# A change to a kernel

A Trainium2 kernel in raw Bass. Each change is traced through the code before it is run; then its result is given, and at the end why.

## The inputs

From the reference program:

~~~python
D_MODEL = 1024
BATCH = 1
SEQ = 256
DEPTH = 2
N_META = 16
DN_HEADS = 4
DN_DK = 128
DN_DV = 128
DN_CONV = 5
DN_CHUNK = 64
DIFF_HEADS = 4
DIFF_D = 64
DIFF_DV = 2 * DIFF_D
MLA_HEADS = 4
MLA_NOPE = 128
MLA_ROPE = 64
MLA_DV = 128
MLA_Q_RANK = 256
MLA_KV_RANK = 128
ROPE_THETA = 10000.0
T5_BUCKETS = 32
T5_MAX_DIST = 128
Q_BLOCK = 128
D_MIX = DN_HEADS * DN_DV + DIFF_HEADS * DIFF_DV + MLA_HEADS * MLA_DV
IN_SPLITS = (
    DN_HEADS * DN_DK,
    DN_HEADS * DN_DK,
    DN_HEADS * DN_DV,
    DN_HEADS * DN_DV,
    2 * DN_HEADS,
    2 * DN_HEADS,
    2 * DIFF_HEADS * DIFF_D,
    2 * DIFF_HEADS * DIFF_D,
    DIFF_HEADS * DIFF_DV,
    MLA_Q_RANK,
    MLA_KV_RANK,
    MLA_ROPE,
)
IN_COLS = 2 * DN_HEADS * DN_DK + 2 * DN_HEADS * DN_DV + 4 * DN_HEADS + 4 * DIFF_HEADS * DIFF_D + DIFF_HEADS * DIFF_DV + MLA_Q_RANK + MLA_KV_RANK + MLA_ROPE
D_FF = 2816
N_EXPERTS = 8
TOP_K = 2
D_FF_EXPERT = 3584
RMS_EPS = 1e-6
~~~

The reference program's inputs, by name, type and shape:

~~~text
x: float32 [1, 256, 1024]
meta_tokens: float32 [16, 1024]
rel_bias_table: float32 [32, 4]
attn_norm_w: float32 [2, 1024]
w_in: float32 [2, 1024, 4048]
dn_conv_w: float32 [2, 5, 1536]
dn_a_log: float32 [2, 2, 4]
dn_dt_bias: float32 [2, 2, 4]
dn_norm_w: float32 [2, 128]
diff_q_norm_w: float32 [2, 64]
diff_k_norm_w: float32 [2, 64]
diff_lambda: float32 [2, 4, 64]
diff_subln_w: float32 [2, 128]
mla_q_lat_norm_w: float32 [2, 256]
mla_w_uq: float32 [2, 256, 768]
mla_kv_lat_norm_w: float32 [2, 128]
mla_w_ukv: float32 [2, 128, 1024]
mla_q_norm_w: float32 [2, 192]
mla_k_norm_w: float32 [2, 192]
w_out: float32 [2, 1536, 1024]
ffn_norm_w: float32 [2, 1024]
ffn_w_gate: float32 [1, 1024, 2816]
ffn_w_up: float32 [1, 1024, 2816]
ffn_w_down: float32 [1, 2816, 1024]
router_w: float32 [1, 1024, 8]
moe_w_gate: float32 [1, 8, 1024, 3584]
moe_w_up: float32 [1, 8, 1024, 3584]
moe_w_down: float32 [1, 8, 3584, 1024]
~~~

## The kernel

This version passes the check below. Parts that the changes do not touch are left out, as marked.

~~~python
import math
from contextlib import ExitStack
import numpy as np
import concourse.bass as bass
from concourse import mybir
F32 = mybir.dt.float32
F32R = mybir.dt.float32r
ALU = mybir.AluOpType
ACT = mybir.ActivationFunctionType
AX = mybir.AxisListType
P = 128
D = 1024
KT = D // P
SEQ = 256
META = 16
T = SEQ + META
DEPTH = 2
H = 4
TAPS = 5
CHUNK = 128
LEVELS = 7
MR = 64
QRANK, KVRANK = 256, 128
IN_COLS = 4048
COL_BA, COL_DF, COL_CQ, COL_KV, COL_KR = 2048, 2064, 3600, 3856, 3984
D_MIX = 1536
FF = 2816
FT = FF // P
NEXP = 8
FE = 3584
EPS = 1e-6
BUCKETS = 32
KEYS = [(0, 96), (96, 88), (184, 88)]
QUERIES = [KEYS, [(16, 128), (144, 128)]]
FIRST = [0, META]
SKEW = 184
SKEW_W = SKEW + T
C_ATT, C_FFN, C_CONV, C_DNN, C_SUB = 0, 8, 16, 76, 77
C_QL, C_KL, C_MQ, C_MQR, C_MK, C_MKR = 78, 80, 81, 82, 83, 84
C_DQ, C_DK, C_AL, C_DT, C_LAM = 85, 86, 87, 88, 89
NPAR = 93
M_ID, M_ONE, M_B64, M_B16, M_TRI, M_TRIM = 0, 1, 2, 3, 4, 6
M_LV = 7
NMAT = M_LV + 2 * LEVELS
EXP_LN = "natural_log_exp_and_others"
RAW_SLOTS = 6
FRONT = (2, 3, 6, 7)
SCATTER = (5, 6, 7, 0)
UNIT = 2048
PART = UNIT // 2
SPLITS = 4
def shape_constants():
# ... lines 53 to 70 left out
    rot[:, 0] = np.tile(np.cos(ang), (2, 1))
    rot[:, 1] = np.tile(np.sin(ang), (2, 1))
# ... lines 73 to 112 left out
    def __init__(self, sem, names):
        self.sem, self.names, self.turn = sem, {n: i + 1 for i, n in enumerate(names)}, -1
        self.order, self.n = list(names), 0
    def begin(self, layer):
        self.turn, self.n = layer, 0
    def mark(self, inst, *name):
        assert self.order[self.n] == name, (self.order[self.n], name)
        self.n += 1
        inst.then_inc(self.sem, 1)
    def wait(self, eng, layer, *name):
        eng.wait_ge(self.sem, layer * len(self.order) + self.names[name])
class Chain:
    def __init__(self, eng, sem):
        self.eng, self.sem, self.n = eng, sem, 0
    def __call__(self, inst):
        self.n += 1
        inst.then_inc(self.sem, 1)
        self.eng.wait_ge(self.sem, self.n)
def dn_orders():
# ... lines 132 to 148 left out
        dve += [("m_mask", n)]
        pe += [("m_x", n)]
        act += [("m_x", n)]
        pe += [("m_up", n)]
        dve += [("m_T", n)]
    pe += [("m_vnew",)]
    act += [("m_vnew",)]
    pe += [("m_out",), ("m_state",)]
    dve += [("m_out",), ("m_state",)]
    for s in range(2):
        dve += [("rows", s, d) for d in range(2)]
        pe += [("rows", s, d) for d in range(2)]
        dve += [(x, s, d) for d in range(2) for x in ("cols", "diff")]
        act += [(x, s, d) for d in range(2) for x in ("decay", "erow", "expcols")]
        dve += [("prod", s, d) for d in range(2)]
        for n in range(LEVELS):
            for d in range(2):
                dve += [("mask", s, n, d)]
                pe += [("x", s, n, d)]
                if n:
                    act += [("x", s, n, d)]
            for d in range(2):
                if n:
                    pe += [("up", s, n, d)]
                dve += [("T", s, n, d)]
        for x in ("ks", "vnew", "out"):
            pe += [(x, s, d) for d in range(2)]
        dve += [("r", s, d) for d in range(2)]
        act += [("vnew", s, d) for d in range(2)]
        dve += [("out", s, d) for d in range(2)]
        if s == 0:
            pe += [("state", s, d) for d in range(2)]
            dve += [("state", s, d) for d in range(2)]
    return pe, act, dve
def attention_orders(nq, extra_pe, extra_act, extra_dve):
    n = H * nq
    pe, act, dve = list(extra_pe), list(extra_act), list(extra_dve)
    for i in range(n + 2):
        if i < n:
            pe.append(("scores", i))
            dve.append(("max", i))
            act.append(("exp", i))
        if 1 <= i <= n:
            dve.append(("probs", i - 1))
            pe.append(("turn", i - 1))
            if i % nq == 0:
                h = i // nq - 1
                act.append(("turned", h))
                pe.append(("pv", h))
        if i >= 2 and (i - 1) % nq == 0:
            dve.append(("o", (i - 1) // nq - 1))
    return pe, act, dve
def program(nc, a, out):
    ctx = ExitStack()
    with ctx:
        def sem(name):
            return ctx.enter_context(nc.semaphore(name))
        at = [((nc.sbuf_base + 63) // 64) * 64]
        def sb(name, shape, dt=F32, offset=None):
            size = int(np.prod(shape[1:])) * 4
            if offset is None:
                offset = at[0]
                at[0] += (size + 31) // 32 * 32
                assert at[0] <= nc.sbuf_usable_end, (name, at[0])
            return nc.alloc_sbuf_tensor_at(name, list(shape), dt, offset=offset)
        raw = sb("raw", [P, RAW_SLOTS, UNIT])
        split_at = at[0]
# ... lines 216 to 236 left out
        def region(start):
            where = [start]
            def put(name, shape, dt=F32):
                size = (int(np.prod(shape[1:])) * 4 + 31) // 32 * 32
                t = nc.alloc_sbuf_tensor_at(name, list(shape), dt, offset=where[0])
                where[0] += size
                assert where[0] <= nc.sbuf_usable_end, (name, where[0])
                return t
            return put, where
        put, mark = region(work)
# ... lines 247 to 265 left out
        put, mark = region(y_at)
# ... lines 267 to 270 left out
        put, mark = region(u_at)
# ... lines 272 to 275 left out
        put, mark = region(split_at)
        batch = []
        for d in range(2):
            batch.append({x: put(f"dn_{x}{d}", [P, H, P]) for x in ("AT", "M", "T", "TT", "X", "PT", "Vb", "DT")})
        put, mark = region(y_at)
# ... lines 281 to 288 left out
        put, mark = region(y_at)
# ... lines 290 to 292 left out
        put, mark = region(split_at)
# ... lines 294 to 298 left out
        put, mark = region(qkv_at)
# ... lines 300 to 302 left out
        put, mark = region(u_at)
# ... lines 304 to 308 left out
        put, mark = region(work)
# ... lines 310 to 313 left out
        put, mark = region(work)
# ... lines 315 to 321 left out
        put, mark = region(work)
# ... lines 323 to 342 left out
        ps = ctx.enter_context(nc.psum_tensor("ps", [P, 8, 512], F32))
        scratch = nc.dram_tensor("bias_rows", (H, P, 544), F32, kind="Internal").ap()
# ... lines 345 to 359 left out
        dve_chain, act_chain = sem("dve_chain"), sem("act_chain")
# ... lines 361 to 363 left out
        for l in range(DEPTH):
# ... lines 365 to 367 left out
            o = attention_orders(
# ... lines 369 to 371 left out
                [("kr_w",), ("kr",)] + [("qrot", hh) for hh in range(H)])
            ml.append([Steps(sem(f"ml{l}_{e}"), x) for e, x in zip(("pe", "act", "dve"), o)])
        fr_pe = Steps(sem("fr_pe"), [("logits",)] + [("u", q) for q in range(4)] + [("h", q) for q in range(4)] + [("rank",)])
        fr_act = Steps(sem("fr_act"), [("u", q) for q in range(4)] + [("h", q) for q in range(4)] + [("gate_exp",)])
        fr_dve = Steps(sem("fr_dve"), [("logits",), ("top",)] + [("u", q) for q in range(4)] + [("mask",), ("slots",)])
        silu_done, eh_ready, turned, et_hi_ready, et_ready = (sem(x) for x in (
            "silu_done", "eh_ready", "turned", "et_hi_ready", "et_ready"))
        sel_ready, gathered, xe_hi_ready, xe_lo_ready = (sem(x) for x in ("sel_ready", "gathered", "xe_hi_ready", "xe_lo_ready"))
        crowd_ready, moe_done = sem("crowd_ready"), sem("moe_done")
        ecol_ready, gslot_ready = sem("ecol_ready"), sem("gslot_ready")
        sel_t_ready, ye_f_ready, ye_hi_ready, ye_ready, scattered, acc_added = (sem(x) for x in (
            "sel_t_ready", "ye_f_ready", "ye_hi_ready", "ye_ready", "scattered", "acc_added"))
        mat = lambda n: mats[:, n, :]
        ident = mat(M_ID)
        ones = mat(M_ONE)
        bc = lambda ap, axis, n: ap.unsqueeze(axis).to_broadcast(
            list(ap.shape[:axis]) + [n] + list(ap.shape[axis:]))
        heads = lambda ap: ap.rearrange("p (h n) -> p h n", h=H)
        units, groups = [], []
        def unit(nk, width, *pieces):
            units.append((nk, width, pieces))
            return len(units) - 1
        def group(consumer, members):
            groups.append((consumer, members, sum(1 for g in groups if g[0] == consumer) + 1))
            return len(groups) - 1
        w_in, w_out = a["w_in"], a["w_out"]
        plan = []
        for l in range(DEPTH):
            def cols_of(c0, n, l=l):
                return w_in[l, :, c0:c0 + n].rearrange("(k p) n -> p k n", p=P)
            ph = {"in": [], "out": [], "gate": [], "up": [], "down": []}
            for c0 in list(range(0, 2048, 256)) + [COL_CQ]:
                ph["in"].append(group("act", [unit(KT, 256, (0, cols_of(c0, 256)))]))
            ph["in"].append(group("act", [unit(
                KT, 256, (0, cols_of(COL_KV, P)), (P, cols_of(COL_KR, MR)),
                (P + 64, cols_of(COL_BA, 32)), (P + 96, cols_of(COL_BA + 8, 32)))]))
            for c0 in range(COL_DF, COL_CQ, 256):
                ph["in"].append(group("act", [unit(KT, 256, (0, cols_of(c0, 256)))]))
            for g in range(4):
                ph["out"].append(group("dve", [
# ... lines 412 to 425 left out
        NU = len(units)
# ... lines 427 to 430 left out
        def raw_view(u):
            nk, width, _ = units[u]
            return raw[:, u % RAW_SLOTS, 0:nk * width].rearrange("p (k n) -> p k n", k=nk)
        def half(u, i):
            nk, width, _ = units[u]
            k0 = i * ((nk + 1) // 2)
            k1 = nk if i else (nk + 1) // 2
            return 2 * u + i, k0, k1 - k0, raw[:, u % RAW_SLOTS, k0 * width:k1 * width]
        def w_view(tiles, u, i):
            n, _, nk, r = half(u, i)
            return tiles[n % SPLITS][:, 0:r.shape[1]].rearrange("p (k n) -> p k n", k=nk)
        EU = 42
        NPASS = 2
# ... lines 444 to 446 left out
            def load(n, slot, dst_k, src):
                sp.wait_ge(lo_ready, 2 * (n - RAW_SLOTS + 1))
                v = raw[:, slot, :].rearrange("p (k n) -> p k n", k=dst_k)
                sp.dma_start(v, src).then_inc(raw_full[slot], 16)
            def wide(w, e, c, half):
                v = a[w][0].rearrange("e (k p) (c n) -> e c p k n", p=P, n=512)
                return v[e, c, :, 4 * half:4 * half + 4, :]
            def tall(e, c, half):
                v = a["moe_w_down"][0].rearrange("e (c k p) n -> e c p k n", p=P, k=4)
                return v[e, c, :, 2 * half:2 * half + 2, :]
# ... lines 457 to 478 left out
        def _(sp):
            for u, (nk, width, pieces) in enumerate(units):
                if u >= RAW_SLOTS:
                    sp.wait_ge(lo_ready, 2 * (u - RAW_SLOTS + 1))
                v = raw_view(u)
                for c0, src in pieces:
                    sp.dma_start(v[:, :, c0:c0 + src.shape[2]], src).then_inc(raw_full[u % RAW_SLOTS], 16)
            moe_stream(sp)
            sp.wait_ge(moe_done, 1)
            sp.dma_start(out[0].rearrange("(t p) n -> p t n", p=P), acc[:, :, :]).then_inc(out_sent, 16)
            sp.wait_ge(out_sent, 16)
# ... lines 490 to 510 left out
        def _(act):
# ... lines 512 to 514 left out
            def hi_upto(u):
                while split[0] <= min(u, NU - 1):
                    n = split[0]
                    act.wait_ge(raw_full[n % RAW_SLOTS], raw_target[n])
                    for i in range(2):
                        q, _, _, r = half(n, i)
                        if q >= SPLITS:
                            act.wait_ge(half_used, q - SPLITS + 1)
                        nc.scalar.activation(w_hi[q % SPLITS][:, 0:r.shape[1]], r, ACT.Copy).then_inc(hi_ready, 1)
                    split[0] += 1
            def root(cs, scale, bias_col=61):
                k = stat[0]
                stat[0] += 1
                act.wait_ge(stat_filled, k + 1)
                if k >= 2:
                    act.wait_ge(rstd_used, k - 1)
                lt = rstd[:, k % 2, cs]
                nc.scalar.activation(lt, ps[:, 4 + k % 2, 0:cs.stop - cs.start], ACT.Ln,
                                     bias=cols[:, 60:61], scale=scale).then_inc(log_taken, 1)
                act.wait_ge(log_taken, k + 1)
                nc.scalar.activation(lt, lt, ACT.Exp, bias=cols[:, bias_col:bias_col + 1],
                                     scale=-0.5).then_inc(rstd_ready, 1)
            def hi_of_u(c0, src):
                for k in range(KT):
                    n_u[0] += 1
                    act.wait_ge(u32_ready, n_u[0])
                    nc.scalar.activation(u_hi[:, k, c0:T], src[:, k, c0:T], ACT.Copy).then_inc(uhi_ready, 1)
            def conv_silu(l, j):
                act.wait_ge(conv_done, 6 * l + j + 1)
                nc.scalar.activation(qkv[:, 2 * j:2 * j + 2, :], cacc[:, j % 2, :, :], ACT.Silu).then_inc(conv_act, 1)
            act.wait_ge(consts_in, 16 * 8)
            act.wait_ge(init_dve, 1)
            for l in range(DEPTH):
# ... lines 548 to 594 left out
                S = dn_act
                S.begin(l)
                dve_w = lambda *x: dn_dve.wait(act, l, *x)
                pe_w = lambda *x: dn_pe.wait(act, l, *x)
                act.wait_ge(evac["act"], groups[plan[l]["in"][9]][2])
                S.mark(nc.scalar.activation(e_beta[:, :], beta_t[:, :], ACT.Exp, scale=-1.0), "e_beta")
# ... lines 601 to 639 left out
                for name, i in S.order[1:]:
# ... lines 641 to 648 left out
                    else:
                        pe_s.wait(act, 0, "turn", nq * i + nq - 1)
                        if i >= 2:
                            pe_s.wait(act, 0, "pv", i - 2)
                        for t, (_, m) in enumerate(KEYS):
                            fin = nc.scalar.activation(pts[0:m, i % 2, t, c0:T], ps[0:m, 4 + t, c0:T], ACT.Copy)
# ... lines 655 to 672 left out
                for name, i in S.order[15:]:
                    if name == "exp":
                        m = qt[i % nq][1]
                        dve_s.wait(act, 0, "max", i)
                        if i >= 2:
                            dve_s.wait(act, 0, "probs", i - 2)
                        col = 32 + 4 * (i % 2)
                        S.mark(nc.scalar.activation(ss[0:m, i % 2, 0, :], ps[0:m, i % 4, 0:T], ACT.Exp, scale=sc,
                                                    bias=cols[0:m, col:col + 1], accum_out=cols[0:m, col + 2:col + 3]), name, i)
                    else:
                        pe_s.wait(act, 0, "turn", nq * i + nq - 1)
                        if i >= 2:
                            pe_s.wait(act, 0, "pv", i - 2)
                        for t, (_, m) in enumerate(KEYS):
                            fin = nc.scalar.activation(pts[0:m, i % 2, t, c0:T], ps[0:m, 4 + t, c0:T], ACT.Copy)
# ... lines 688 to 693 left out
                if l == 0:
                    hi_of_u(c0, u32)
                    for j, g in enumerate(plan[l]["gate"]):
# ... lines 697 to 699 left out
                        if j >= 2:
                            act.wait_ge(evac["dve"], groups[plan[l]["up"][j - 2]][2])
                        nc.scalar.activation(sg[:, j % 2, :, :], ps[:, 2 * (g % 2):2 * (g % 2) + 2, 0:T],
                                             ACT.Silu).then_inc(evac["act"], 1)
                    hi_upto(groups[plan[l]["down"][-1]][1][-1])
            S = fr_act
# ... lines 706 to 713 left out
            def hi(q0, j, m):
                slot = mslot(j // 2)
                if j % 2 == 0:
                    act.wait_ge(raw_full[slot], arrived[slot] + 16 * (m + 1))
                act.wait_ge(half_used, q0 + j - SPLITS + 1)
                nc.scalar.activation(w_hi[(2 * NU + j) % SPLITS][:, :], raw[:, slot, PART * (j % 2):PART * (j % 2) + PART],
                                     ACT.Copy).then_inc(hi_ready, 1)
            def silu(item, c, q_gate):
                act.wait_ge(half_used, q_gate + 1)
                act.wait_ge(eh_ready, 7 * item + c + 1)
                nc.scalar.activation(eg[:, :], ps[:, 0, :], ACT.Silu).then_inc(silu_done, 1)
            def et_high(item, c, q_down):
                act.wait_ge(turned, 7 * item + c + 1 + 1)
                act.wait_ge(half_used, q_down)
                nc.scalar.activation(et_hi[:, :, :], heads(ps[:, 2, :]), ACT.Copy).then_inc(et_hi_ready, 1)
            def experts(pas):
                with act.Fori(0, NEXP) as e:
# ... lines 731 to 762 left out
        def _(dve):
            V = nc.vector
# ... lines 765 to 770 left out
            def lo_upto(u):
                while split[0] <= min(u, NU - 1):
                    n = split[0]
                    for i in range(2):
                        q, _, _, r = half(n, i)
                        dve.wait_ge(hi_ready, q + 1)
                        V.tensor_tensor(w_lo[q % SPLITS][:, 0:r.shape[1]], r, w_hi[q % SPLITS][:, 0:r.shape[1]].bitcast(F32),
                                        ALU.subtract).then_inc(lo_ready, 1)
                    split[0] += 1
            used_n = [0]
            def squares(*tiles):
                for i, t in enumerate(tiles):
                    g = len(pieces)
                    if g >= 4:
                        dve.wait_ge(*pieces[g - 4])
                    V.tensor_tensor(sq[0:t.shape[0], g % 4, 0:t.shape[1]], t, t, ALU.mult).then_inc(squares_ready, 1)
                    if i < len(tiles) - 1:
                        used_n[0] += 1
                        pieces.append((squares_used, used_n[0]))
                    else:
                        jobs[0] += 1
                        pieces.append((stat_filled, jobs[0]))
            def factor(cs):
                k = applied[0]
                dve.wait_ge(rstd_ready, k + 1)
                applied[0] += 1
                return rstd[:, k % 2, cs]
            def norm_jobs(todo):
                for i, (tiles, _) in enumerate(todo):
                    squares(*tiles)
                    if i:
                        todo[i - 1][1]()
                todo[-1][1]()
            def model_norm(l, col, c0, dst):
                cs = slice(c0, T)
                squares(*[h[:, k, cs] for k in range(KT)])
                r = factor(cs)
                for k in range(KT):
                    V.scalar_tensor_tensor(dst[:, k, cs], h[:, k, cs], par[:, l, col + k:col + k + 1], r,
                                           ALU.mult, ALU.mult).then_inc(u32_ready, 1)
                V.memset(cols[:, 59:60], 0.0).then_inc(rstd_used, 1)
            def model_low(c0, src):
                for k in range(KT):
                    ulo[0] += 1
                    dve.wait_ge(uhi_ready, ulo[0])
                    i = V.tensor_tensor(u_lo[:, k, c0:T], src[:, k, c0:T], u_hi[:, k, c0:T].bitcast(F32), ALU.subtract)
                    i.then_inc(ulo_ready, 1)
# ... lines 818 to 822 left out
            dve.wait_ge(consts_in, 16 * 8)
            V.tensor_copy(table_b[:, :, :], bc(table[:, :], 2, P)).then_inc(init_dve, 1)
            for hh in range(H):
                dve.wait_ge(init_pe, hh + 1)
# ... lines 827 to 829 left out
            for l in range(DEPTH):
# ... lines 831 to 864 left out
                def unit_len(i):
                    def go():
                        r = factor(cs)
                        V.tensor_tensor(qkv[:, i, :], qkv[:, i, :], r, ALU.mult).then_inc(rstd_used, 1)
                    return go
                def weighted(parts):
                    def go():
                        r = factor(cs)
                        for dst, c in parts:
                            rows = dst.shape[0]
                            i = V.scalar_tensor_tensor(dst, dst, p_(c, rows), r[0:rows], ALU.mult, ALU.mult)
                        i.then_inc(rstd_used, 1)
                    return go
# ... lines 878 to 881 left out
                S = dn_dve
                S.begin(l)
                act_w = lambda *x: dn_act.wait(dve, l, *x)
                pe_w = lambda *x: dn_pe.wait(dve, l, *x)
                own = lambda *x: S.wait(dve, l, *x)
                link(V.tensor_scalar(a_t[:, :], a_t[:, :], p_(C_DT, 8), None, ALU.add))
                S.mark(V.scalar_tensor_tensor(x_abs[:, :], a_t[:, :], -1.0, a_t[:, :], ALU.mult, ALU.max), "abs")
# ... lines 889 to 909 left out
                V.tensor_scalar(mm_t["T"][:, :], mat(M_TRIM), g_m, None, ALU.mult)
                S.mark(V.tensor_scalar(mm_t["TT"][:, :], ident, b_m, None, ALU.mult), "m_rows")
# ... lines 912 to 917 left out
                X = {k: v[:, :] for k, v in mm_t.items()}
# ... lines 919 to 921 left out
                link(V.tensor_tensor(X["AT"], mt[:, 2, :], X["DT"], ALU.mult))
                link(V.tensor_tensor(X["AT"], X["AT"], ps[:, 7, P:2 * P], ALU.mult))
# ... lines 924 to 929 left out
                    S.mark(V.tensor_tensor(X["M"], X["AT"], mat(M_LV + n), ALU.mult), "m_mask", n)
# ... lines 931 to 933 left out
                        V.tensor_tensor(X["TT"], ident, X["M"], ALU.subtract)
                        S.mark(V.tensor_tensor(X["T"], ident, ps[:, 1, 0:P], ALU.subtract), "m_T", 0)
                    else:
                        pe_w("m_up", n)
                        V.tensor_tensor(X["TT"], X["TT"], ps[:, 2, 0:P], ALU.subtract)
                        S.mark(V.tensor_tensor(X["T"], X["T"], ps[:, 3, 0:P], ALU.subtract), "m_T", n)
# ... lines 940 to 946 left out
                for s in range(2):
                    tiles = [s, 1 - s]
                    tok = [slice(META + P * t, META + P * t + P) for t in tiles]
                    B = [{k: v[:, :, :] for k, v in batch[d].items()} for d in range(2)]
# ... lines 951 to 953 left out
                        V.tensor_tensor(B[d]["T"], bc(mat(M_TRI + d), 1, H), bc(gd[d], 2, P), ALU.mult)
                        S.mark(V.tensor_tensor(B[d]["TT"], bc(ident, 1, H), bc(bd[d], 2, P), ALU.mult), "rows", s, d)
                    for d in range(2):
                        c, b = 16 * d, 4 * d
                        pe_w("rows", s, d)
                        link(V.tensor_copy(cols[:, c:c + 4], ps[:, b + 2, 0:4]))
                        V.tensor_tensor(cols[:, c + 4:c + 8], ps[:, b + 2, 4:8], cols[:, c:c + 4], ALU.subtract)
                        S.mark(V.tensor_copy(cols[:, c + 8:c + 12], ps[:, b + 2, 4:8]), "cols", s, d)
                        for hh in range(H):
                            i = V.tensor_scalar(B[d]["DT"][:, hh], ps[:, b, P * hh:P * hh + P], cols[:, c + hh:c + hh + 1],
                                                0.0, ALU.subtract, ALU.min)
                        S.mark(i, "diff", s, d)
                    for d in range(2):
                        c, b, t = 16 * d, 4 * d, tiles[d]
                        act_w("expcols", s, d)
                        V.tensor_tensor(B[d]["QE"], qkv[:, 0:4, tok[d]], B[d]["QE"], ALU.mult)
                        V.tensor_tensor(B[d]["KW"], k_tok[:, t, :, :], bc(cols[:, c + 4:c + 8], 2, P), ALU.mult)
                        V.tensor_tensor(B[d]["Vb"], v_tok[:, t, :, :], bc(bd[d], 2, P), ALU.mult)
                        link(V.tensor_tensor(B[d]["DT"], B[d]["DT"], bc(mat(M_TRI + d), 1, H), ALU.mult))
                        V.tensor_tensor(B[d]["PT"], qk[:, t, :, :], B[d]["DT"], ALU.mult)
                        link(V.tensor_tensor(B[d]["AT"], kk[:, t, :, :], B[d]["DT"], ALU.mult))
                        V.scalar_tensor_tensor(cols[:, c + 12:c + 16], bd[d], -1.0, cols[:, c:c + 4], ALU.mult, ALU.mult)
                        S.mark(V.tensor_tensor(B[d]["AT"], B[d]["AT"], heads(ps[:, b + 1, :]), ALU.mult), "prod", s, d)
                    for n in range(LEVELS):
                        for d in range(2):
                            if n:
                                pe_w("x", s, n - 1, d)
                                own("T", s, n - 1, d)
                            else:
                                own("prod", s, d)
                            S.mark(V.tensor_tensor(B[d]["M"], B[d]["AT"], bc(mat(M_LV + LEVELS * d + n), 1, H), ALU.mult),
                                   "mask", s, n, d)
                        for d in range(2):
                            b = 4 * d
                            if n == 0:
                                own("mask", s, 0, d)
                                pe_w("x", s, 0, d)
                                V.tensor_tensor(B[d]["TT"], bc(ident, 1, H), B[d]["M"], ALU.subtract)
                                i = V.tensor_tensor(B[d]["T"], bc(ident, 1, H), heads(ps[:, b, :]), ALU.subtract)
                            else:
                                pe_w("up", s, n, d)
                                i = V.tensor_tensor(B[d]["TT"], B[d]["TT"], heads(ps[:, b + 1, :]), ALU.subtract)
                                if n < LEVELS - 1:
                                    i = V.tensor_tensor(B[d]["T"], B[d]["T"], heads(ps[:, b + 2, :]), ALU.subtract)
                            S.mark(i, "T", s, n, d)
                    for d in range(2):
                        c, b = 16 * d, 4 * d
                        pe_w("ks", s, d)
                        link(V.tensor_tensor(B[d]["T"], heads(ps[:, b + 3, :]), bc(cols[:, c + 12:c + 16], 2, P), ALU.mult))
                        S.mark(V.tensor_tensor(B[d]["Vb"], B[d]["Vb"], B[d]["T"], ALU.add), "r", s, d)
                    for d in range(2):
                        pe_w("out", s, d)
                        src = heads(ps[:, 4 * d + 2, :])
                        if s == 0:
                            i = V.tensor_copy(o_dn[:, :, tok[d]], src)
                        else:
                            own("out", 0, 1 - d)
                            i = V.tensor_tensor(o_dn[:, :, tok[d]], o_dn[:, :, tok[d]], src, ALU.add)
                        S.mark(i, "out", s, d)
                    if s == 0:
                        for d in range(2):
                            c, b = 16 * d, 4 * d
                            pe_w("state", s, d)
                            st = state[:, 4 * d:4 * d + 4, :]
                            link(V.tensor_tensor(st, st, bc(cols[:, c + 8:c + 12], 2, P), ALU.mult))
                            S.mark(V.tensor_tensor(st, st, heads(ps[:, b + 1, :]), ALU.add), "state", s, d)
                own("out", 1, 1)
                def finish(src, tile, w, cs_, gate):
                    def go():
                        r = factor(cs_)
                        k = tile % 2
                        i = V.scalar_tensor_tensor(yt[:, k, cs_], src, w, r, ALU.mult, ALU.mult)
                        i.then_inc(rstd_used, 1)
                        dve.wait_ge(rstd_used, applied[0])
                        if gate is not None:
                            link(V.tensor_tensor(yt[:, k, cs_], yt[:, k, cs_], gate, ALU.mult))
                        link(V.tensor_copy(y_hi[:, tile, cs_], yt[:, k, cs_]))
                        V.tensor_tensor(y_lo[:, tile, cs_], yt[:, k, cs_], y_hi[:, tile, cs_].bitcast(F32), ALU.subtract)
                    return go
                norm_jobs([([o_dn[:, i, :]], finish(o_dn[:, i, :], i, p_(C_DNN), cs, z[:, i, :])) for i in range(H)])
                qt = QUERIES[l]
                nq = len(qt)
                pe_s, act_s, S = df[l]
                S.begin(0)
                lp = par[0:64, l, C_LAM:C_LAM + 4].rearrange("p (a b) -> p a b", b=2)
                S.mark(V.tensor_tensor(lam[0:64, 2:4], lp[:, :, 0], lp[:, :, 1], ALU.mult), "lam_p")
                act_s.wait(dve, 0, "lam")
                link(V.tensor_tensor(lam[:, 5:6], lam[:, 1:2], lam[:, 0:1], ALU.subtract))
                V.tensor_scalar(lam[:, 4:5], p_(C_SUB), 1.0 - lam_init, None, ALU.mult)
                S.mark(V.tensor_scalar(lam[:, 6:7], lam[:, 5:6], -lam_init, None, ALU.add), "lam")
                if l == 0:
                    dve.wait_ge(bias_in, 16 * H)
                for name, i in S.order[2:]:
                    q0, m = qt[i % nq]
                    col = 32 + 4 * (i % 2)
                    rc = 48 + 2 * (i % 2)
                    if name == "max":
                        pe_s.wait(dve, 0, "scores", i)
                        for c in range(2):
                            fin = V.scalar_tensor_tensor(ss[0:m, i % 2, c, :], ps[0:m, 2 * (i % 2) + c, 0:T], 0.125,
                                                         bias[0:m, i // nq, SKEW - q0:SKEW - q0 + T], ALU.mult, ALU.add)
                        link(fin)
                        S.mark(V.tensor_reduce(cols[0:m, col:col + 2], ss[0:m, i % 2, :, :], AX.X, ALU.max, negate=True), name, i)
                    elif name == "probs":
                        act_s.wait(dve, 0, "exp", i)
                        if i < 2:
                            S.wait(dve, 0, "lam")
                        if i >= 2:
                            pe_s.wait(dve, 0, "turn", i - 2)
                        link(V.reciprocal(cols[0:m, rc:rc + 2], cols[0:m, col + 2:col + 4]))
                        V.tensor_scalar(pr[0:m, i % 2, :], ss[0:m, i % 2, 0, :], cols[0:m, rc:rc + 1], None, ALU.mult)
                        link(V.tensor_tensor(cols[0:m, rc + 1:rc + 2], cols[0:m, rc + 1:rc + 2], lam[0:m, 6:7], ALU.mult))
                        S.mark(V.scalar_tensor_tensor(pr[0:m, i % 2, :], ss[0:m, i % 2, 1, :], cols[0:m, rc + 1:rc + 2],
                                                      pr[0:m, i % 2, :], ALU.mult, ALU.add), name, i)
                    else:
                        pe_s.wait(dve, 0, "pv", i)
                        S.mark(V.tensor_copy(dq[:, i, c0:T], ps[:, 7, 0:T - c0]), name, i)
                S.wait(dve, 0, "o", H - 1)
# ... lines 1072 to 1083 left out
                def norm_k(hh):
                    def go():
                        r = factor(cs)
                        V.scalar_tensor_tensor(mkn[:, hh, :], mkn[:, hh, :], p_(C_MK), r, ALU.mult, ALU.mult)
                        V.tensor_tensor(mkr[:, hh, :], kr_w[:, :], r[0:MR], ALU.mult).then_inc(rstd_used, 1)
                    return go
# ... lines 1090 to 1099 left out
                for name, i in S.order[6:]:
# ... lines 1101 to 1103 left out
                    if name == "max":
                        pe_s.wait(dve, 0, "scores", i)
                        raw_max = cols[0:m, 52 + i % 2:53 + i % 2]
                        link(V.tensor_reduce(raw_max, ps[0:m, i % 4, 0:T], AX.X, ALU.max, negate=True))
# ... lines 1108 to 1114 left out
                    else:
                        pe_s.wait(dve, 0, "pv", i)
                        link(V.tensor_copy(y_hi[:, 8 + i, cso], ps[:, 7, 0:T - c0]))
                        S.mark(V.tensor_tensor(y_lo[:, 8 + i, cso], ps[:, 7, 0:T - c0], y_hi[:, 8 + i, cso].bitcast(F32),
                                               ALU.subtract), name, i)
                def add_to_h(g, k):
                    dve.wait_ge(half_used, 2 * groups[g][1][-1] + 2)
                    hs = h[:, 2 * k:2 * k + 2, cso]
                    V.tensor_tensor(hs, hs, ps[:, 2 * (g % 2):2 * (g % 2) + 2, 0:T - c0], ALU.add).then_inc(evac["dve"], 1)
# ... lines 1124 to 1130 left out
                if l == 0:
                    dve.wait_ge(u32_ready, ulo[0] + KT)
                    model_low(c0, u32)
                    for j, g in enumerate(plan[l]["up"]):
# ... lines 1135 to 1142 left out
                        V.tensor_tensor(hid_lo[:, 2 * j:2 * j + 2, :], hid_f[:, j % 2, :, :],
                                        hid_hi[:, 2 * j:2 * j + 2, :].bitcast(F32), ALU.subtract).then_inc(hid_ready, 1)
                    for k, g in enumerate(plan[l]["down"]):
                        for u in groups[g][1]:
                            lo_upto(u + 1)
                        add_to_h(g, k)
            S = fr_dve
# ... lines 1150 to 1157 left out
            def first_max(src, top, one):
                link(V.tensor_reduce(top, src, AX.X, ALU.max))
                link(V.tensor_tensor(eq, src, wide(top), ALU.is_equal))
                link(V.scalar_tensor_tensor(cand, eq, -16.0, iota8, ALU.mult, ALU.add))
                link(V.tensor_reduce(ix, cand, AX.X, ALU.min))
                link(V.tensor_scalar(ix, ix, 16.0, None, ALU.add))
                link(V.tensor_tensor(one, iota8, wide(ix), ALU.is_equal))
# ... lines 1165 to 1173 left out
            S.mark(V.tensor_tensor(msk, o1, o2, ALU.add), "mask")
# ... lines 1175 to 1186 left out
            link(V.tensor_reduce(cols[:, 58:59], ps[:, 0, 16:24], AX.X, ALU.max))
            V.tensor_scalar(crowd[:, :], cols[:, 58:59], P + 0.5, None, ALU.is_gt).then_inc(crowd_ready, 1)
            dve.wait_ge(crowd_ready, 1)
            def lo(q0, j):
                dve.wait_ge(hi_ready, q0 + j + 1)
                V.tensor_tensor(w_lo[(2 * NU + j) % SPLITS][:, :], raw[:, mslot(j // 2), PART * (j % 2):PART * (j % 2) + PART],
                                w_hi[(2 * NU + j) % SPLITS][:, :].bitcast(F32), ALU.subtract).then_inc(lo_ready, 1)
            def hidden(item, c, q_up):
                dve.wait_ge(silu_done, 7 * item + c + 1)
                dve.wait_ge(half_used, q_up + 1)
                dve.wait_ge(turned, 7 * item + c + 1)
                V.tensor_tensor(eh[:, :], eg[:, :], ps[:, 1, :], ALU.mult).then_inc(eh_ready, 1)
            def et_low(item, c):
                dve.wait_ge(et_hi_ready, 7 * item + c + 1)
                V.tensor_tensor(et_lo[:, :, :], heads(ps[:, 2, :]), et_hi[:, :, :].bitcast(F32),
                                ALU.subtract).then_inc(et_ready, 1)
            def experts(pas):
                with dve.Fori(0, NEXP) as e:
# ... lines 1205 to 1216 left out
                    V.tensor_copy(xe_lo[:, 0:4, :], heads(ps[:, 7, :]))
                    V.tensor_copy(xe_lo[:, 4:8, :], heads(ps[:, 2, :])).then_inc(xe_lo_ready, 1)
                    q0 = 2 * base
                    for j in range(8):
# ... lines 1221 to 1240 left out
                    dve.wait_ge(ye_hi_ready, item + 1)
                    V.tensor_tensor(ye_lo[:, :], ye_f[:, :], ye_hi[:, :].bitcast(F32), ALU.subtract).then_inc(ye_ready, 1)
                    dve.wait_ge(scattered, item + 1)
                    fr_act.wait(dve, 0, "h", 3)
# ... lines 1245 to 1256 left out
        def _(pe):
# ... lines 1258 to 1260 left out
            def three(o, w, x, first, last):
                mm(o, w[0], x[0], start=first, stop=False)
                mm(o, w[1], x[0], start=False, stop=False)
                return mm(o, w[0], x[1], start=False, stop=last)
            def sums(rows, which=M_ONE, width=T):
                k = stat[0]
                stat[0] += 1
                if k >= 2:
                    pe.wait_ge(log_taken, k - 1)
                for i, r in enumerate(rows):
                    piece[0] += 1
                    pe.wait_ge(squares_ready, piece[0])
                    last = mm(ps[:, 4 + k % 2, 0:width], mat(which)[0:r], sq[0:r, (piece[0] - 1) % 4, 0:width],
                              start=(i == 0), stop=(i == len(rows) - 1))
                    last.then_inc(squares_used if i < len(rows) - 1 else stat_filled, 1)
            def bank_free(g):
                if g >= 2:
                    consumer, _, count = groups[g - 2]
                    pe.wait_ge(evac[consumer], count)
            def stream(g, x, cs, kt0=None):
                bank_free(g)
                width = cs.stop - cs.start
# ... lines 1283 to 1307 left out
            for l in range(DEPTH):
# ... lines 1309 to 1338 left out
                S = dn_pe
# ... lines 1340 to 1374 left out
                X = {k: v[:, :] for k, v in mm_t.items()}
# ... lines 1376 to 1397 left out
                for s in range(2):
                    tiles = [s, 1 - s]
                    tok = [slice(META + P * t, META + P * t + P) for t in tiles]
                    B = [{k: v for k, v in batch[d].items()} for d in range(2)]
# ... lines 1402 to 1412 left out
                    for n in range(LEVELS):
                        for d in range(2):
                            b = 4 * d
                            dve_w("mask", s, n, d)
                            if n == 0:
                                act_w("expcols", s, d)
                            for hh in range(H):
                                o = ps[:, b, P * hh:P * hh + P]
                                if n == 0:
                                    i = tp(o, B[d]["M"][:, hh, :], ident)
                                else:
                                    i = mm(o, B[d]["M"][:, hh, :], B[d]["T"][:, hh, :], start=True, stop=True)
                            S.mark(i, "x", s, n, d)
                        for d in range(2):
                            if n == 0:
                                continue
                            b = 4 * d
                            act_w("x", s, n, d)
                            for hh in range(H):
                                i = mm(ps[:, b + 1, P * hh:P * hh + P], B[d]["X"][:, hh, :], B[d]["TT"][:, hh, :], start=True, stop=True)
                            if n < LEVELS - 1:
                                for hh in range(H):
                                    i = mm(ps[:, b + 2, P * hh:P * hh + P], B[d]["TT"][:, hh, :], B[d]["X"][:, hh, :], start=True, stop=True)
                            S.mark(i, "up", s, n, d)
                    for d in range(2):
                        dve_w("T", s, LEVELS - 1, d)
                        for hh in range(H):
                            i = mm(ps[:, 4 * d + 3, P * hh:P * hh + P], qkv[:, 4 + hh, tok[d]], state[:, 4 * d + hh, :], start=True, stop=True)
                        S.mark(i, "ks", s, d)
                    for d in range(2):
                        dve_w("r", s, d)
                        for hh in range(H):
                            i = mm(ps[:, 4 * d, P * hh:P * hh + P], B[d]["TT"][:, hh, :], B[d]["Vb"][:, hh, :], start=True, stop=True)
                        S.mark(i, "vnew", s, d)
                    for d in range(2):
                        act_w("vnew", s, d)
                        for hh in range(H):
                            o = ps[:, 4 * d + 2, P * hh:P * hh + P]
# ... lines 1451 to 1461 left out
                def attention(S, act_s, dve_s, scores_of, v_of, bank_of_scores, first):
                    for name, i in S.order[first:]:
                        if name == "scores":
                            scores_of(i)
                        elif name == "turn":
                            q0, m = qt[i % nq]
                            dve_s.wait(pe, 0, "probs", i)
                            if i % nq == 0:
                                if i:
                                    act_s.wait(pe, 0, "turned", i // nq - 1)
                                else:
                                    pe.wait_ge(log_taken, stat[0])
# ... lines 1474 to 1476 left out
                        else:
                            act_s.wait(pe, 0, "turned", i)
                            if i:
                                dve_s.wait(pe, 0, "o", i - 1)
# ... lines 1481 to 1487 left out
                def scores_df(i):
                    q0, m = qt[i % nq]
                    hh = i // nq
                    if i >= 2:
                        dve_s.wait(pe, 0, "max", i - 2)
                    if i == 0:
                        dve_s.wait(pe, 0, "lam")
                    for c in range(2):
                        r = slice(64 * c, 64 * c + 64)
                        fin = mm(ps[0:m, 2 * (i % 2) + c, 0:T], dq[r, hh, q0:q0 + m], dk[r, hh, :], start=True, stop=True)
                    S.mark(fin, "scores", i)
# ... lines 1499 to 1529 left out
                def scores_ml(i):
                    q0, m = qt[i % nq]
                    hh = i // nq
                    if i >= 4:
                        act_s.wait(pe, 0, "exp", i - 4)
                    if i == 0:
                        dve_s.wait(pe, 0, "qrot", H - 1)
                    mm(ps[0:m, i % 4, 0:T], mqn[:, hh, q0:q0 + m], mkn[:, hh, :], start=True, stop=False)
                    fin = mm(ps[0:m, i % 4, 0:T], mqr[:, hh, q0:q0 + m], mkr[:, hh, :], start=False, stop=True)
                    S.mark(fin, "scores", i)
# ... lines 1540 to 1553 left out
            S = fr_pe
# ... lines 1555 to 1563 left out
            for q in range(8):
# ... lines 1565 to 1571 left out
                S.mark(i, what, q % 4)
            fr_dve.wait(pe, 0, "mask")
            msk = rl[:, 6, :, :]
            mm(ps[:, 0, 0:8], mat(M_TRI), msk[:, 0], start=True, stop=True)
# ... lines 1576 to 1581 left out
            def pair(j, nk):
                return tuple(w[(2 * NU + j) % SPLITS][:, :].rearrange("p (k n) -> p k n", k=nk) for w in (w_hi, w_lo))
            def wide(q0, j0, bank):
                for i in range(4):
                    pe.wait_ge(lo_ready, q0 + j0 + i + 1)
                    wh, wl = pair(j0 + i, 2)
                    for k in range(2):
                        kt = 2 * i + k
                        last = three(ps[:, bank, :], (xe_hi[:, kt, :], xe_lo[:, kt, :]), (wh[:, k, :], wl[:, k, :]),
                                     kt == 0, kt == KT - 1)
                    last.then_inc(half_used, 1)
            def tall(q0, j0, first, last_one):
                for f in range(4):
                    pe.wait_ge(lo_ready, q0 + j0 + f + 1)
                    wh, wl = pair(j0 + f, 1)
                    for b in range(2):
                        cb = slice(512 * b, 512 * b + 512)
                        last = three(ps[:, 3 + b, :], (et_hi[:, f, :], et_lo[:, f, :]), (wh[:, 0, cb], wl[:, 0, cb]),
                                     first and f == 0, last_one and f == 3)
                    last.then_inc(half_used, 1)
            def turn_hidden(item, c):
                pe.wait_ge(eh_ready, 7 * item + c + 1 + 1)
                pe.wait_ge(et_ready, 7 * item + c + 1)
                for f in range(4):
                    i = nc.tensor.transpose(ps[:, 2, P * f:P * f + P], eh[:, P * f:P * f + P], ident)
                i.then_inc(turned, 1)
            def chunk(item, c, q, first):
                pe.wait_ge(silu_done, 7 * item + c)
                wide(q, 8, 0)
                turn_hidden(item, c - 1)
                pe.wait_ge(eh_ready, 7 * item + c + 1)
                wide(q, 12, 1)
                pe.wait_ge(et_ready, 7 * item + c + 1)
                tall(q, 16, first, False)
# ... lines 1616 to 1656 left out
_INPUTS = ["rel_bias_table", "w_in", "mla_w_uq", "mla_w_ukv", "w_out", "ffn_w_gate", "ffn_w_up", "ffn_w_down",
           "router_w", "moe_w_gate", "moe_w_up", "moe_w_down"]
def kernel(**inputs):
# ... lines 1660 to 1668 left out
    aps = {k: nc.dram_tensor(f"in_{k}", v.shape, mybir.dt.from_np(v.dtype), kind="ExternalInput").ap() for k, v in arrays.items()}
    out = nc.dram_tensor("out_h", (1, SEQ, D), F32, kind="ExternalOutput").ap()
# ... lines 1671 to 1674 left out
~~~

## The check

Each version is built for the chip and then run in the instruction-level simulator with its race detector on. The run must end, and the outputs must be finite and agree with the reference within bounds. A version can fail by a data race, a semaphore race, a deadlock, NaN or inf, wrong values, a read of memory that it has not written, or a refusal by the build. The simulator fills memory that was never written with NaN and refuses most reads of bytes that still belong to an earlier tile. The race detector takes semaphore waits and drains, with what follows from them, as order. Queue order serves between TensorE's matmuls and transposes, except in the row-tile case below; on another engine it does not order a compute instruction's write after an earlier compute instruction's read, whatever the distance. It also counts as data races, when nothing orders them, two engines on one PSUM bank and 32-partition quadrant, reads included; two matmuls from different row tiles of one tiling mode into one bank and quadrant; and two Pool instructions in which different Q7 cores both read or both write the same 16 partitions, the cores being counted from each operand's start partition. A wait on an engine's compute instruction covers its earlier compute instructions. Most reads of SBUF or PSUM bytes last written under another tensor's name are refused, padding included.

## Change 1, to the kernel above

~~~diff
--- before.py
+++ after.py
@@ -161,16 +161,18 @@
         dve += [(x, s, d) for d in range(2) for x in ("cols", "diff")]
         act += [(x, s, d) for d in range(2) for x in ("decay", "erow", "expcols")]
         dve += [("prod", s, d) for d in range(2)]
+        dve += [("mask", s, 0, d) for d in range(2)]
         for n in range(LEVELS):
             for d in range(2):
-                dve += [("mask", s, n, d)]
+                dve += [("T", s, n, d)]
+                if n < LEVELS - 1:
+                    dve += [("mask", s, n + 1, d)]
+            for d in range(2):
                 pe += [("x", s, n, d)]
                 if n:
                     act += [("x", s, n, d)]
-            for d in range(2):
-                if n:
-                    pe += [("up", s, n, d)]
-                dve += [("T", s, n, d)]
+            if n:
+                pe += [("up", s, n, d) for d in range(2)]
         for x in ("ks", "vnew", "out"):
             pe += [(x, s, d) for d in range(2)]
         dve += [("r", s, d) for d in range(2)]
@@ -182,19 +184,20 @@
     return pe, act, dve
 def attention_orders(nq, extra_pe, extra_act, extra_dve):
     n = H * nq
-    pe, act, dve = list(extra_pe), list(extra_act), list(extra_dve)
+    pe, act, dve = list(extra_pe) + [("scores", 0)], list(extra_act), list(extra_dve)
     for i in range(n + 2):
+        if i + 1 < n:
+            pe.append(("scores", i + 1))
         if i < n:
-            pe.append(("scores", i))
             dve.append(("max", i))
             act.append(("exp", i))
+        if i >= 2 and (i - 1) % nq == 0:
+            pe.append(("pv", (i - 1) // nq - 1))
         if 1 <= i <= n:
             dve.append(("probs", i - 1))
             pe.append(("turn", i - 1))
             if i % nq == 0:
-                h = i // nq - 1
-                act.append(("turned", h))
-                pe.append(("pv", h))
+                act.append(("turned", i // nq - 1))
         if i >= 2 and (i - 1) % nq == 0:
             dve.append(("o", (i - 1) // nq - 1))
     return pe, act, dve
@@ -387,6 +390,10 @@
         bc = lambda ap, axis, n: ap.unsqueeze(axis).to_broadcast(
             list(ap.shape[:axis]) + [n] + list(ap.shape[axis:]))
         heads = lambda ap: ap.rearrange("p (h n) -> p h n", h=H)
+        def level_cols(x, n, odd, hh=None):
+            size = 1 << n
+            flat = x[:, :, :].rearrange("p h n -> p (h n)") if hh is None else x[:, hh, :]
+            return flat.rearrange("p (c o i) -> p c o i", o=2, i=size)[:, :, odd, :]
         units, groups = [], []
         def unit(nk, width, *pieces):
             units.append((nk, width, pieces))
@@ -974,15 +981,13 @@
                         link(V.tensor_tensor(B[d]["AT"], kk[:, t, :, :], B[d]["DT"], ALU.mult))
                         V.scalar_tensor_tensor(cols[:, c + 12:c + 16], bd[d], -1.0, cols[:, c:c + 4], ALU.mult, ALU.mult)
                         S.mark(V.tensor_tensor(B[d]["AT"], B[d]["AT"], heads(ps[:, b + 1, :]), ALU.mult), "prod", s, d)
+                    def mask(n, d):
+                        S.mark(V.tensor_tensor(B[d]["M"], B[d]["AT"], bc(mat(M_LV + LEVELS * d + n), 1, H), ALU.mult),
+                               "mask", s, n, d)
+                    for d in range(2):
+                        own("prod", s, d)
+                        mask(0, d)
                     for n in range(LEVELS):
-                        for d in range(2):
-                            if n:
-                                pe_w("x", s, n - 1, d)
-                                own("T", s, n - 1, d)
-                            else:
-                                own("prod", s, d)
-                            S.mark(V.tensor_tensor(B[d]["M"], B[d]["AT"], bc(mat(M_LV + LEVELS * d + n), 1, H), ALU.mult),
-                                   "mask", s, n, d)
                         for d in range(2):
                             b = 4 * d
                             if n == 0:
@@ -992,10 +997,18 @@
                                 i = V.tensor_tensor(B[d]["T"], bc(ident, 1, H), heads(ps[:, b, :]), ALU.subtract)
                             else:
                                 pe_w("up", s, n, d)
-                                i = V.tensor_tensor(B[d]["TT"], B[d]["TT"], heads(ps[:, b + 1, :]), ALU.subtract)
                                 if n < LEVELS - 1:
-                                    i = V.tensor_tensor(B[d]["T"], B[d]["T"], heads(ps[:, b + 2, :]), ALU.subtract)
+                                    t_c = level_cols(batch[d]["T"], n, d)
+                                    V.tensor_tensor(t_c, t_c, ps[:, b + 2, 0:H * P // 2].rearrange(
+                                        "p (c i) -> p c i", i=1 << n), ALU.subtract)
+                                t_c = level_cols(batch[d]["TT"], n, 1 - d)
+                                i = V.tensor_tensor(t_c, t_c, ps[:, b + 1, 0:H * P // 2].rearrange(
+                                    "p (c i) -> p c i", i=1 << n), ALU.subtract)
                             S.mark(i, "T", s, n, d)
+                            if n < LEVELS - 1:
+                                if n == 0:
+                                    own("T", s, 0, d)
+                                mask(n + 1, d)
                     for d in range(2):
                         c, b = 16 * d, 4 * d
                         pe_w("ks", s, d)
@@ -1049,6 +1062,8 @@
                     rc = 48 + 2 * (i % 2)
                     if name == "max":
                         pe_s.wait(dve, 0, "scores", i)
+                        if i >= 2:
+                            S.wait(dve, 0, "probs", i - 2)
                         for c in range(2):
                             fin = V.scalar_tensor_tensor(ss[0:m, i % 2, c, :], ps[0:m, 2 * (i % 2) + c, 0:T], 0.125,
                                                          bias[0:m, i // nq, SKEW - q0:SKEW - q0 + T], ALU.mult, ALU.add)
@@ -1428,11 +1443,14 @@
                                 continue
                             b = 4 * d
                             act_w("x", s, n, d)
+                            hp = P // 2
                             for hh in range(H):
-                                i = mm(ps[:, b + 1, P * hh:P * hh + P], B[d]["X"][:, hh, :], B[d]["TT"][:, hh, :], start=True, stop=True)
+                                i = mm(ps[:, b + 1, hp * hh:hp * hh + hp], B[d]["X"][:, hh, :],
+                                       level_cols(B[d]["TT"], n, 1 - d, hh), start=True, stop=True)
                             if n < LEVELS - 1:
                                 for hh in range(H):
-                                    i = mm(ps[:, b + 2, P * hh:P * hh + P], B[d]["TT"][:, hh, :], B[d]["X"][:, hh, :], start=True, stop=True)
+                                    i = mm(ps[:, b + 2, hp * hh:hp * hh + hp], B[d]["TT"][:, hh, :],
+                                           level_cols(B[d]["X"], n, d, hh), start=True, stop=True)
                             S.mark(i, "up", s, n, d)
                     for d in range(2):
                         dve_w("T", s, LEVELS - 1, d)
~~~

### Trace

1. Hunks in order.
 - `dn_orders`: DVE order becomes mask 0 for both d, then per level T(n,d), mask(n+1,d). PE order stays x, x, up, up. ACT order is unchanged.
 - `attention_orders`: scores run one more ahead on PE. pv h moves to iteration (h+1)·nq+1, before that iteration's turn.
 - `level_cols`: a view of half the column blocks of a [P,H,P] tile.
 - DVE delta loop: `mask(n, d)` is hoisted. T and TT are updated on half their columns from `ps[:, b+2, 0:256]` and `ps[:, b+1, 0:256]`.
 - df `max`: adds `S.wait(dve, 0, "probs", i - 2)`.
 - PE up: 64-column outputs at `hp*hh` in banks b+1 and b+2.

2. Do the marks match the lists? The DVE code emits mask(0,0), mask(0,1), then T(0,0), mask(1,0), T(0,1), mask(1,1), and so on to T(6,0), T(6,1) without a mask. The list appends in that order, with the same `n < LEVELS - 1` guard. PE's x(n,0), x(n,1), up(n,0), up(n,1), with no up at n=0, also agrees. The `Steps.mark` assert holds for the printed parts.

3. Two waits before mask were removed: `pe_w("x", s, n - 1, d)` and `own("T", s, n - 1, d)`. Can mask(n+1,d) overwrite M while it is being read? At n=0 the readers are PE's transpose, covered by `pe_w("x", s, 0, d)`, and the DVE `TT = ident - M`, an earlier instruction covered by the kept `own("T", s, 0, d)`. At n=3 only PE x(3,d) reads M. T(3,d) first waits `pe_w("up", s, 3, d)`, and up follows x on PE, whose matmuls the Trainium skill states complete in program order. The write of mask(4) over mask(3) is ordered through the same PE wait.

4. PE x(n,d) reads T and waits only on mask(n,d). Is T(n-1,d) complete by then? mask(n,d) is marked after T(n-1,d) on the one DVE semaphore, so its count includes T(n-1,d). A wait on an engine's compute instruction covers its earlier compute instructions, and both half-column writes are included. The TT read in up(n,d) gets the same cover.

5. PSUM banks, with b=0 or 4. x(1,d) writes bank b, last read by DVE T(0,d), which mask(1,d) covers. x(n,d) for larger n overwrites a bank that ACT copied to X; up(n-1,d) had waited `act_w("x", ...)`. up(n,d) writes b+1 and b+2, read by T(n-1,d), which precedes mask(n,d). While DVE reads banks 1 and 2 for T(n,0), PE may write 5 and 6; these are separate banks. For d=0, x(n+1,0) in bank 0 can start while T(n,1) reads 5 and 6: also separate.

6. DVE in-place accesses: T(n,d) reads what T(n-1,d) wrote on the same engine. T(n,d) waits up(n,d), which waits ACT x(n,d), which follows PE x(n,d) and so mask(n,d). That is a semaphore path, not merely queue order. Level 6 leaves T alone, and `ks` later gates the reuse of T.

7. Is the correct half updated? x gives X = MᵀT, b+1 gives XᵀTT = TT·M·TT, and b+2 gives T·X = T·Mᵀ·T. TT is block diagonal at level n, so TT·M·TT has M's column half, and T·Mᵀ·T has M's row half. vnew computes TTᵀ·Vb = T·Vb, and AT carries `mat(M_TRI + d)`. With the forward d=0 run (tiles [s,1-s]), AT is upper: rows even, columns odd. The same M_TRI serves as a prefix count in `mm(ps[:, 0, 0:8], mat(M_TRI), msk[:, 0]...)`, which fits upper. So TT needs odd = 1 = 1-d and T needs even = 0 = d, as coded; d=1 is mirrored. The omitted columns are exact zeros, since block-diagonal factors contribute only zero products there. The mask constants in `shape_constants` are left out; M is in any case AT, triangular, times a mask.

8. Packing. Level 1: size 2, per head c=32, i=2, so 64 columns; flat c=128 and i=2 give 256. Level 4: size 16, per head 4×16 = 64; flat 16×16 = 256. Level 6: size 64, per head 1×64, flat 4×64. Head hh lands at 64·hh, and because 128 is a multiple of 2·size, the flat chunks list heads in order. The DVE operands have equal [128,c,i] shapes, fp32, one PSUM input, all starting at partition 0.

9. Is the matmul operand legal? The moving operand is [128,c,i] with dim 0 stepping partitions and two element steps, into a contiguous 64-column fp32 output within one bank. The element counts agree. Each matmul is its own start/stop group, so clearing bits in the shared bank loses no data. `level_cols` is given handles on both sides: `batch[d]["T"]` on DVE, and PE's B keeps `v`. Nothing printed makes a builder refuse it.

10. Attention order with nq=3, n=12. PE: scores 0, 1, 2, turn 0, scores 3, turn 1, scores 4, turn 2, scores 5, pv 0, turn 3, ..., turn 11, pv 3. The final pv falls at i=13, inside `range(n + 2)`. With nq=2, n=8 the last pv falls at i=9. Every step appears once.

11. Deadlock? scores(i+1) in df waits max(i-1), which needs scores(i-1) and probs(i-3); the latter needs turn(i-5). All sit earlier on PE. pv 0 waits turned 0; ACT reaches it after exp 3, which needs scores 3, and turn 2, both earlier. DVE's o 0 comes after max 4 and probs 3; probs 3 needs exp 3 and turn 1. turn 3 needs probs 3 and turned 0. No cycle.

12. df buffers: `ss[i%2]` is rewritten by max i, and PE's path through turn(i-2) has vanished, because scores i is now issued before turn(i-2). For i=2 that would leave probs 0's read unordered on DVE. The new `S.wait(dve, 0, "probs", i - 2)` closes it, and probs(i-2) precedes max(i) in the list. `pr` and the rc columns still wait on turn(i-2). `pts[h%2]` still waits pv(h-2).

13. MLA `max` received no such wait. raw_max at column 52+i%2 was read by max(i-2). For max 2, the `link` in max 1 waits for a later DVE instruction, covering max 0's read. ACT's ss write keeps `dve_s.wait(act, 0, "probs", i - 2)`. Bank i%4 keeps the exp(i-4) wait.

14. Scores 2 in MLA now enters bank 2 ahead of turn 0, so it no longer inherits probs 0 → exp 0 → every ACT extra. The printed guard is qrot H-1 from scores 0. Which engine last read bank 2 in the projections lies in left-out lines; no fault can be rested on that. Turn outputs in banks 4 to 6 retain the log_taken wait.

15. Weighing: no printed line yields a fault. The riskiest new access is max i overwriting `ss` after scores moved ahead, closed by the added probs wait; next is M's rewrite, closed by up(n) and by own T at level 0. The remaining doubt is MLA scores 2 in bank 2. The forecast is that it passes.

Verdict before the run: it passes the check (chance of passing: 80 in 100).

### Result

The version passed the check.

## Why change 1 passed

A near version failed with a data race:

~~~text
RaceCondition: Single-core race (core 0)
WRITE(ss_132) without proper synchronization with prior op READ(ss_132) which is DVE instruction #413, but this WRITE is only synchronized with DVE instructions through #412.
[cut]
~~~

From that version to this one:

~~~diff
--- before.py
+++ after.py
@@ -1063,4 +1063,6 @@
                     if name == "max":
                         pe_s.wait(dve, 0, "scores", i)
+                        if i >= 2:
+                            S.wait(dve, 0, "probs", i - 2)
                         for c in range(2):
                             fin = V.scalar_tensor_tensor(ss[0:m, i % 2, c, :], ps[0:m, 2 * (i % 2) + c, 0:T], 0.125,
~~~

The riskiest place is the differential attention's `ss[0:m, i % 2, c, :]`, which max i rewrites after probs i-2 has read it. Both run on the Vector engine, and on that engine the check does not let queue order place a write after an earlier read; the message applies that rule.

In the kernel before the change PE issued turn(i-2) before scores i. Turn waits `dve_s.wait(pe, 0, "probs", i)`, so max's wait on scores i carried the end of probs(i-2). The new order issues scores 2 before turn 0, and that path is gone. The line `S.wait(dve, 0, "probs", i - 2)` restores it directly.

The near version lacks only this wait. Its message names a WRITE of `ss_132` against a READ by DVE instruction #413, synchronized only through #412. Likely #413 is the last probs instruction, which reads `ss[0:m, i % 2, 1, :]`, and #412 is the `link`ed multiply by `lam[0:m, 6:7]` just before it, whose wait covers itself but not its successor.

In the delta loop, the dropped `pe_w("x", s, n - 1, d)` is replaced through `pe_w("up", s, n, d)`, since up follows x on PE, and at level 0 by the kept waits plus `own("T", s, 0, d)`. Chip behaviour: not run.

The trace in hindsight. The forecast was right. Step 12 decided it: it saw that turn(i-2) no longer precedes scores i, named probs 0's unordered read for i=2, and closed it with the added wait. That is the near version's failure.



Step 7 rested on left-out constants: the upper shape of `M_TRI` was inferred from its use as a prefix count. Step 14 left open which engine last read bank 2 before MLA scores 2, because those lines are left out. The pass settles both for the simulator only. Step 13's account of raw_max also leaned on MLA max and probs lines that are partly left out.

To carry over. When a change issues one engine's step earlier, list every wait that other engines drew through that step's predecessors. A Vector buffer rewritten after a Vector read then needs a wait that covers the last reader, or an explicit drain; a chain wait on the instruction before that reader falls one short.
